# A change to a kernel

A Trainium2 kernel in raw Bass. Each change is traced through the code before it is run; then its result is given, and at the end why.

## The inputs

From the reference program:

~~~python
D_MODEL = 1024
BATCH = 1
SEQ = 512
DEPTH = 1
CTX_LEN = 256
GRID_W = 64
N_SUBLAYERS = 3
D_FF = 2816
FFN_HALF = 0.5
GLA_HEADS = 4
GLA_DK = 64
GLA_DV = 128
GLA_GATE_RANK = 16
GLA_GATE_NORMALIZER = 16.0
HGRN_HEADS = 4
HGRN_DK = 128
HGRN_DV = 128
GLA_QK = GLA_HEADS * GLA_DK
GLA_V = GLA_HEADS * GLA_DV
HGRN_K = HGRN_HEADS * HGRN_DK
HGRN_V = HGRN_HEADS * HGRN_DV
MIX_WIDTH = GLA_V + HGRN_V
IN_SPLITS = (GLA_QK, GLA_QK, GLA_V, GLA_V, GLA_GATE_RANK, GLA_GATE_RANK, HGRN_K, HGRN_K, HGRN_K, HGRN_V, HGRN_V)
IN_WIDTH = sum(IN_SPLITS)
CHUNK = 32
LN_EPS = 1e-5
NORM_EPS = 1e-6
POS_THETA = 10000.0
DN_ALPHA = (2.0 * DEPTH) ** 0.25
DN_BETA = (8.0 * DEPTH) ** -0.25
kernel_name = "hybrid_gla_hgrn2_dit_layer"
_drawn_inputs = setup_inputs
def setup_inputs(seed: int = 0) -> dict:
    key = jax.random.key(seed)
    ks = jax.random.split(key, 24)
    f32 = jnp.float32
    def w(k, shape, fan_in, scale=1.0):
        return jax.random.normal(k, shape, f32) * (scale * fan_in ** -0.5)
    def noise(k, shape, scale):
        return jax.random.normal(k, shape, f32) * scale
    n_mod = 3 * N_SUBLAYERS
    return {
        "x": jax.random.normal(ks[0], (BATCH, SEQ, D_MODEL), f32),
        "c": jax.random.normal(ks[1], (BATCH, D_MODEL), f32),
        "ctx": jax.random.normal(ks[2], (BATCH, CTX_LEN, D_MODEL), f32),
        "c_ctx": jax.random.normal(ks[3], (D_MODEL,), f32),
        "w_ada": w(ks[4], (DEPTH, D_MODEL, n_mod * D_MODEL), D_MODEL, 0.5),
        "b_ada": noise(ks[5], (DEPTH, n_mod * D_MODEL), 0.02),
        "ln_gain": 1.0 + noise(ks[6], (DEPTH, N_SUBLAYERS, D_MODEL), 0.05),
        "ln_bias": noise(ks[7], (DEPTH, N_SUBLAYERS, D_MODEL), 0.02),
        "ffn1_w_in": w(ks[8], (DEPTH, D_MODEL, 2 * D_FF), D_MODEL),
        "ffn1_w_out": w(ks[9], (DEPTH, D_FF, D_MODEL), D_FF, DN_BETA),
        "w_mix_in": w(ks[10], (DEPTH, D_MODEL, IN_WIDTH), D_MODEL),
        "gla_a2_fwd": w(ks[11], (DEPTH, GLA_GATE_RANK, GLA_QK), GLA_GATE_RANK),
        "gla_a2_bwd": w(ks[12], (DEPTH, GLA_GATE_RANK, GLA_QK), GLA_GATE_RANK),
        "gla_a_bias_fwd": noise(ks[13], (DEPTH, GLA_QK), 0.1),
        "gla_a_bias_bwd": noise(ks[14], (DEPTH, GLA_QK), 0.1),
        "hgrn_lb_logits": noise(ks[15], (2, DEPTH + 1, HGRN_K), 0.1),
        "gla_norm_gain": 1.0 + noise(ks[16], (DEPTH, GLA_DV), 0.05),
        "hgrn_norm_gain": 1.0 + noise(ks[17], (DEPTH, HGRN_DV), 0.05),
        "w_mix_out": w(ks[18], (DEPTH, MIX_WIDTH, D_MODEL), MIX_WIDTH, DN_BETA),
        "ffn2_w_in": w(ks[19], (DEPTH, D_MODEL, 2 * D_FF), D_MODEL),
        "ffn2_w_out": w(ks[20], (DEPTH, D_FF, D_MODEL), D_FF, DN_BETA),
    }
def setup_inputs(seed=0):
    import zlib
    import numpy as np
    out = dict(_drawn_inputs(seed))
    spreads = {}
    factors = {'ctx': 7.275,
     'c_ctx': 8.0,
     'b_ada': 5.222,
     'gla_a2_fwd': 3.587,
     'gla_a_bias_fwd': 8.0,
     'gla_a_bias_bwd': 8.0,
     'hgrn_lb_logits': 8.0,
     'gla_norm_gain': 8.0,
     'hgrn_norm_gain': 8.0}
    for name, (base, spread) in spreads.items():
        noise = np.random.default_rng([zlib.crc32(name.encode()), seed]).standard_normal(out[name].shape)
        drawn = base * np.exp(spread * noise) if base else spread * noise
        out[name] = jnp.asarray(drawn.astype(out[name].dtype))
    for name, factor in factors.items():
        out[name] = (out[name] * factor).astype(out[name].dtype)
    return out
~~~

## The kernel

This version passes the check below. Parts that the changes do not touch are left out, as marked.

~~~python
import itertools
from contextlib import ExitStack
import concourse.bass as bass
from concourse import mybir
F32 = mybir.dt.float32
F32R = mybir.dt.float32r
I32 = mybir.dt.int32
ALU = mybir.AluOpType
ACT = mybir.ActivationFunctionType
P = 128
D = 1024
KT = D // P
FF = 2816
CTX, SEQ = 256, 512
TOK = CTX + SEQ
TT = TOK // 128
TC, TL = CTX // P, SEQ // P
# ... lines 18 to 21 left out
W = 512
ALPHA = 2.0 ** 0.25
C_GQ, C_GK, C_GV, C_GG, C_LR = 0, 256, 512, 1024, 1536
C_RQ, C_RFF, C_RFB, C_RI, C_RG = 1568, 2080, 2592, 3104, 3616
R_BADA, R_GBIAS, R_LB, R_GAIN, R_C = 0, 72, 76, 92, 96
N_CONST, N_ROWS = 94, 112
SLOT = 8 * 256
ADA_FIRST, ADA_BLOCKS, ADA_SLOTS = 8, 36, 6
ADA_SEQ = [0, 4, 1, 5, 2, 6, 3, 7, 8, 9, 10, 11, 20, 21, 22, 23, 24, 12, 16, 13, 17,
           25, 26, 27, 28, 29, 30, 31, 32, 33, 34, 35, 14, 18, 15, 19]
BY_PRODUCTS = 12
# ... lines 33 to 39 stand in the diff
SEVEN_LOADED = {"P1": (0, 0), "P3": (1, 1), "P2": (1, 0)}
WEIGHT_SUMS = ("P5", "P7", "P6", "P4")
LAST_ORDER = [(0, 0), (0, 1), (1, 0), (2, 0), (1, 1), (2, 1)]
FIRST_TURN = (5, 0)
# ... lines 44 to 48 left out
def weight_jobs():
    jobs = []
    def ffn(tag):
        for part, tiles in enumerate(FFN_PARTS[tag]):
# ... lines 53 to 66 left out
    ffn("L2")
    return jobs
JOBS = weight_jobs()
JOB = {key: i for i, key in enumerate(JOBS)}
def last_out_job(key):
    tag, part, half, _ = key
    return JOB["mo", half, 1] if tag == "M" else JOB[tag, "out", part, half, len(OUT_STEPS[FFN_PARTS[tag][part]]) - 1]
L2_FIRST = JOB["L2", "in", 0, 0]
def slot_of(i):
    if i < L2_FIRST:
# ... lines 77 to 82 stand in the diff
    return ADA_SEQ[m] >= 20
def by_sums(m):
    return m >= BY_PRODUCTS
def has_ada_block(key):
    _, kind, part, x, *step = key
    return (part or x >= 2) if kind == "in" else step[0] < 2
ADA_JOBS = [i for i in L1_JOBS if has_ada_block(JOBS[i])]
def ada_of(i):
    m = ADA_FIRST + ADA_JOBS.index(i) if i in ADA_JOBS else None
    return m if m is not None and m < ADA_BLOCKS else None
def late_turn(i):
    return JOBS[i][:2] == ("L1", "out") and ada_of(i) is not None
def counted(keys):
# ... lines 96 to 102 stand in the diff
Y = counted(out_keys("L1") + out_keys("C") + [("M", 0, half, i) for half, i in MERGED_ORDER] + out_keys("L2"))
LAST_TILE = {"L1": TL - 1, "C": TC - 1, "M": TL - 1, "L2": TL - 1}
YS = counted([key for key in Y if key[3] != LAST_TILE[key[0]]])
HID = counted([(tag, part, j) for tag in ("L1", "C", "L2") for part, n in enumerate(FFN_PARTS[tag]) for j in range(n)])
PRE = counted([("ctx", 0, i) for i in range(TC)] + [("lat", 1, i) for i in range(TL)]
              + [("ctx", 1, i) for i in range(TC)] + [("lat", 2, i) for i in range(TL)])
POST = counted([("lat", 0, i) for i in range(TL)] + [("ctx", 0, i) for i in range(TC)]
               + [("lat", s, i) for s in (1, 2) for i in range(TL)])
STAT = counted([("pre", "lat", 0, i) for i in range(TL)] + [("pre", "ctx", 0, i) for i in range(TC)]
               + [("post", "lat", 0, i) for i in range(TL)] + [("pre", "lat", 1, i) for i in range(TL)]
# ... lines 113 to 134 left out
def build(nc, t, out):
    with ExitStack() as ctx:
        def sb(name, shape, dt=F32, where=ctx):
            return where.enter_context(nc.sbuf_tensor(name, shape, dt))
# ... lines 139 to 144 stand in the diff
        h_lo = sb("h_lo", [P, KT, TOK], F32R)
        xl = sb("xl", [P, TL, D])
        ident = sb("ident", [P, P])
        ones = sb("ones", [P, P])
        cols = sb("cols", [P, N_ROWS])
        mods = sb("mods", [P, 72, 2])
        scale1 = sb("scale1", [P, KT, 2])
        lb = sb("lb", [P, 2, 4])
        lb1 = sb("lb1", [P, 2, 4])
        small = sb("small", [P, 32])
# ... lines 155 to 161 stand in the diff
        eps_ln = sb("eps_ln", [P, 1])
        eps_rms = sb("eps_rms", [P, 1])
        smask = sb("smask", [P, SEQ], mybir.dt.bfloat16)
        amask = sb("amask", [P, 2, P], I32)
        a2 = [sb(f"a2_{d}", [96, 256], F32R) for d in range(2)]
        dn = [sb(f"dn{d}", [P, NH]) for d in range(2)]
        fq = [sb(f"fq{d}", [P, NH]) for d in range(2)]
# ... lines 169 to 175 stand in the diff
            w_lo = [sb(f"w_lo{s}", [P, SLOT], F32R, s0) for s in range(2)]
            gain_bias_b = sb("gain_bias_b", [P, 2, D], F32, s0)
            gate_b = sb("gate_b", [P, D], F32, s0)
            xn = sb("xn", [P, D], F32, s0)
            hfull0 = sb("hfull", [P, KT, P], F32, s0)
            with ExitStack() as s3:
                xc = sb("xc", [P, TC, D], F32, s3)
                glu = sb("glu", [P, 2, W], F32, s3)
# ... lines 184 to 193 left out
                    hid_lat = [sb(f"hid_{x}_lat", [P, 11, W], F32R, s1) for x in ("hi", "lo")]
                    gate_lat = sb("gate_lat", [KT, P], F32, s1)
                with ExitStack() as s1:
                    hid_ctx = [sb(f"hid_{x}_ctx", [P, 22, CTX], F32R, s1) for x in ("hi", "lo")]
                    gate_ctx = sb("gate_ctx", [KT, P], F32, s1)
                with ExitStack() as s1:
                    between_h = [sb(f"h_full{i}", [P, KT, P], F32, s1) for i in range(1, TL)]
                    between_xn = sb("xn_other", [P, D], F32, s1)
                    between_sq = sb("x_squares", [P, D], F32, s1)
                    w_hi3, w_lo3 = (sb(f"w_{x}3", [P, SLOT], F32R, s1) for x in ("hi", "lo"))
# ... lines 204 to 206 left out
            with ExitStack() as s3:
                w_hi.append(sb("w_hi2", [P, SLOT], F32R, s3))
                sb("glu_place", [P, 2, W], F32, s3)
# ... lines 210 to 212 left out
        gain_b, bias_b = gain_bias_b[:, 0, :], gain_bias_b[:, 1, :]
        for block in (xc, gain_bias_b):
            ada_slots.append(block[:, :, :].rearrange("p a (b c) -> p (a b) c", c=256))
        left_hi = (h_hi[:, 0:4, SEQ:TOK], h_hi[:, 4:8, SEQ:TOK], h_lo[:, 0:4, 0:256])
# ... lines 217 to 226 stand in the diff
            for kind, (dst, dt) in (("raw", (v_raw, F32)), ("hi", (v_hi, F32R)), ("lo", (v_lo, F32R))):
                for s in range(2):
                    dst.append(sb(f"half_{kind}{s}", [P, SLOT // 2], dt, s2))
                    beside.append(sb(f"beside_{kind}{s}", [P, SLOT // 2], F32, s2))
            X0, L, K, EX = (b[:, 0:TOK] for b in beside[0:4])
            CS = [b[:, TOK:TOK + CTX] for b in beside[0:2]]
            B, C = (beside[4][:, i * SEQ:(i + 1) * SEQ] for i in range(2))
# ... lines 234 to 261 left out
        def x_of(what, i):
            return xl[:, i, :] if what == "lat" else xc[:, i, :]
# ... lines 264 to 267 left out
        def gate_spread(queue, n, tiles_before):
            queue.wait_ge(s_gate_row, 16 * (n + 1))
            queue.wait_ge(s_yev, tiles_before)
            row = gate_dram[n:n + 1].rearrange("o k c -> o (k c)")
            queue.dma_start(gate_b[:, :], row.broadcast_to([P, D])).then_inc(s_gate, 16)
# ... lines 273 to 293 left out
        def h_cols(q):
            what, _, i = list(PRE)[q]
            c0 = (0 if what == "lat" else SEQ) + i * P
            return slice(c0, c0 + P)
        def y_bank(key):
            tag, part, half, i = key
# ... lines 300 to 340 left out
        def left_sign(p):
            return -1.0 if p == "P6" else 1.0
        def left_sums(p, s):
            if p == "P5":
                return sum(SEVEN_STEPS[:s + 1])
            return 11 + (2 * s + ("P6", "P3").index(p) + 1 if p in ("P6", "P3") else 7 + s)
        def halves(row):
            return row.rearrange("p (a b) -> p a b", b=256)
# ... lines 349 to 355 stand in the diff
                return SEVEN_STEPS[key[3]] * W
            if key[1:2] == ("out",):
                return out_k(key[0], key[2], key[4])[1] * W
            return {"LR": KT * 32, "mix": SLOT // 2, "early": SLOT // 2}.get(key[0], SLOT)
        def weights(i):
            narrow, s = JOBS[i][0] in ("mix", "early"), slot_of(i)
            raw, hi, lo = (v_raw, v_hi, v_lo) if narrow else (w_raw, w_hi, w_lo)
            if JOBS[i] == ("LR",):
                return (raw[i % 2][:, 0:KT * 32],) + tuple(x[s][:, 0:KT * 96] for x in (hi, lo))
# ... lines 365 to 371 stand in the diff
            if JOBS[i] != ("LR",):
                return raw, hi, lo
            raw = raw.rearrange("p (k c) -> p k c", c=32).unsqueeze(2).to_broadcast([P, KT, 3, 32])
            return (raw,) + tuple(x.rearrange("p (k u c) -> p k u c", u=3, c=32) for x in (hi, lo))
        def waits_for_tails(i):
            return JOBS[i] in (("mo", 1, 0), ("mo", 0, 1))
# ... lines 378 to 381 left out
        s_x = [sem(f"x{i}_loaded") for i in range(TL)]
# ... lines 383 to 389 left out
        s_w = [sem(f"first_weight_pieces{pair}_loaded") for pair in range(4)]
        s_whi = [sem(f"first_weights{j}_hi_pieces_ready") for j in range(3)]
        s_wlo = [sem(f"first_weights{j}_lo_pieces_ready") for j in range(2)]
        s_third = [sem(f"third_weight_pieces{pair}_loaded") for pair in range(4)]
# ... lines 394 to 398 left out
        s_fturned = sem("first_tokens_turned")
        s_xnT = sem("first_turned_tokens_taken")
        s_fada = sem("first_ada_products_done")
        s_frow = sem("first_ada_rows_taken")
# ... lines 403 to 409 stand in the diff
        s_ada_first = [sem(f"ada_slot{i}_loaded") for i in range(ADA_SLOTS)]
        s_ada_loaded = sem("ada_loaded")
        s_ada_done = sem("ada_products_done")
# ... lines 413 to 420 left out
        s_own = sem("vector_chain")
        s_scale = sem("scale_ready")
        s_stat = sem("stats_ready")
# ... lines 424 to 431 left out
        s_gb = sem("gain_bias_loaded")
# ... lines 433 to 436 left out
        s_xnew = sem("x_updated")
# ... lines 438 to 442 left out
        s_yev = sem("output_tile_added")
# ... lines 444 to 494 left out
        s_kept = sem("early_sums_kept")
        s_joined = sem("sums_joined")
# ... lines 497 to 522 left out
            return 2 * g + d + 1
        def exps(g, d, which):
            return 4 * (n2(g, d) - 1) + which
        block = ctx.enter_context(nc.Block())
# ... lines 527 to 535 stand in the diff
                    tag, _, part, j = key
                    c0 = (sum(FFN_PARTS[tag][:part]) + j) * P
                    src = w2i if tag == "L2" else w1i
                    dst = raw.rearrange("p (k u c) -> p k u c", u=2, c=P)
                    for u in range(2):
                        sp.dma_start(dst[:, :, u, :], src[:, :, u * FF + c0:u * FF + c0 + P]).then_inc(s_loaded[s], 16)
                    return
                if key[1:2] == ("seven",):
                    k0, kk = seven_k(key[3])
                    if key[2] in WEIGHT_SUMS:
                        sp.wait_ge(s_wsum, 16 * WEIGHT_SUMS.index(key[2]) + 16)
                        src = w_sums[WEIGHT_SUMS.index(key[2])]
                    else:
                        row, half = SEVEN_LOADED[key[2]]
                        src = w2o[:, 11 * row:11 * row + 11, half * W:(half + 1) * W]
                    for a, b in ((0, 2), (2, kk)):
                        sp.dma_start(raw[:, a:b, :], src[:, k0 + a:k0 + b, :]).then_inc(s_loaded[s], 16)
                    return
                if key[1:2] == ("out",):
                    tag, _, part, half, step = key
# ... lines 556 to 570 left out
                for a, b in ((0, mid), (mid, kk))[:pieces]:
                    sp.dma_start(dst[:, a:b, :], src[:, k0 + a:k0 + b, c0:c0 + width]).then_inc(s_loaded[s], 16)
            def gain_bias(s):
                for dst, name in ((gain_b, "ln_gain"), (bias_b, "ln_bias")):
                    sp.dma_start(dst[:, :], t[name][s:s + 1, :].broadcast_to([P, D])).then_inc(s_gb, 16)
            def tokens(i):
                sp.dma_start(xl[:, i, :], t["x"][i * P:(i + 1) * P, :]).then_inc(s_x[i], 16)
            tokens(0)
            sp.dma_start(pcol[:, :], t["k_pcol"]).then_inc(s_pcol, 16)
            tokens(1)
            for row, n, name in ((R_BADA, 72, "b_ada"), (R_LB, 16, "hgrn_lb_logits"), (R_GAIN, 1, "gla_norm_gain"),
                                 (R_GAIN + 1, 1, "hgrn_norm_gain")):
                sp.dma_start(rows[row:row + n, :], t[name]).then_inc(s_const, 16)
            for i in range(2, TL):
                tokens(i)
            for pair in range(4):
                for m in (2 * pair, 2 * pair + 1):
                    if m >= ADA_SLOTS:
                        sp.wait_ge(s_fada, m + 1 - ADA_SLOTS)
                    b = ADA_SEQ[m]
                    sp.dma_start(ada_slot(m)[:, :, :], wad[:, :, b * 256:(b + 1) * 256]).then_inc(s_ada_first[m % ADA_SLOTS], 16)
# ... lines 592 to 596 left out
            sp.dma_start(ones[:, :], t["k_ones"]).then_inc(s_ones, 16)
            sp.dma_start(smask[:, :], t["k_smask"][:, 0:SEQ]).then_inc(s_ones, 16)
            for pair in range(4):
                for j in (2, 3):
                    if pair < 3:
                        sp.wait_ge(s_wlo[j - 2], pair + 1)
                    else:
                        sp.wait_ge(s_lo[slot_of(j - 2)], 1)
# ... lines 605 to 609 left out
            sp.wait_ge(s_fada, ADA_SLOTS)
            for j in range(TC):
                sp.dma_start(xc[:, j, :], t["ctx"][j * P:(j + 1) * P, :]).then_inc(s_ctx, 16)
            gain_bias(0)
            for i in range(4, len(JOBS)):
                key = JOBS[i]
                if key == ("mo", 0, 1):
                    sp.wait_ge(s_ld, n2(len(GROUPS) - 1, 1))
                    sp.wait_ge(s_kf, FG[len(GROUPS) - 1, 1] + 1)
                load(i, 1 if key == ("mo", 1, 0) else 2)
                if key == ("mo", 0, 1):
                    sp.wait_ge(s_exp, exps(len(GROUPS) - 1, 1, 3))
                    sp.dma_start(weights(i - 1)[0].rearrange("p (k c) -> p k c", c=W)[:, 2:4, :],
                                 wmo[:, 2:4, W:D]).then_inc(s_loaded[(i - 1) % 2], 16)
                if key == ("mo", 1, 1):
                    sp.wait_ge(s_o, ATT[len(GROUPS) - 1, 0, KT - 1] + 1)
# ... lines 626 to 628 left out
                if key == ("L2", "in", 0, 6):
                    sp.wait_ge(s_xnew, POST["lat", 1, TL - 1] + 1)
# ... lines 631 to 636 left out
        def _(pool):
# ... lines 638 to 674 left out
            for ab in range(2):
                i = JOB["V", 1, ab]
                pool.wait_ge(s_lo[slot_of(i)], USES[i] + 1)
            nc.gpsimd.memset(CS[0][:, CTX - 1:CTX], 0.0).then_inc(s_attz, 1)
            nc.gpsimd.memset(CS[1][:, 0:1], 0.0).then_inc(s_attz, 1)
            def plus_one(g, name):
# ... lines 681 to 683 left out
                nc.gpsimd.tensor_scalar(buf, buf, BIG, 1.0, ALU.min, ALU.add).then_inc(s_sc, 1)
# ... lines 685 to 696 left out
            def copy_weights(p, source):
                pool.dma_start(sum_dram[WEIGHT_SUMS.index(p)], source).then_inc(s_wcopy, 16)
            def add_weights(p, source):
                pool.dma_start(sum_dram[WEIGHT_SUMS.index(p)], source, accum_op=ALU.add, max_dma_last_dim=8192).then_inc(s_wsum, 16)
# ... lines 701 to 736 left out
        def _(act):
            own = [0]
            def link(ins):
                own[0] += 1
                ins.then_inc(s_own_act, 1)
                act.wait_ge(s_own_act, own[0])
            def wait_done(i):
                act.wait_ge(s_done[slot_of(i)], USES[i] + 1)
            def split_hi(i):
                if i >= len(JOBS):
                    return
                s, n = slot_of(i), USES[i]
                raw, hi, _ = split_views(i)
# ... lines 750 to 756 stand in the diff
                    act.wait_ge(s_tailu, n2(len(GROUPS) - 1, 1))
                nc.scalar.activation(hi, raw, ACT.Copy).then_inc(s_hi[s], 1)
            def std_of(what, stream, s, a, b):
                act.wait_ge(s_stat, STAT[what, stream, s, b - 1] + 1)
                c = stat_col(stream, 0)
                nc.scalar.activation(std[:, c + a:c + b], mv[:, c + a:c + b, 1], ACT.Sqrt, bias=eps_ln[:, :]
                                     ).then_inc(s_std, 1)
# ... lines 764 to 770 stand in the diff
            def modulate(q, k0=0, k1=KT, last=False):
                what, s, i = list(PRE)[q]
                v = 1 if what == "ctx" else 0
                act.wait_ge(s_scale, 4 + s)
# ... lines 775 to 779 left out
                for k in range(k0, k1):
                    ins = nc.scalar.activation(h_full(q)[:, k, :], ps[:, turn_banks(q)[k // 4], (k % 4) * P:(k % 4 + 1) * P],
                                               ACT.Identity, bias=mods[:, (3 * s + 1) * KT + k, v:v + 1],
                                               scale=scale1[:, k, v:v + 1])
# ... lines 784 to 820 left out
            def left_high(p, s):
                n = seven_number(p, s)
                if n == 2:
                    wait_done(JOB["L2", "in", 0, 21])
                if n >= 3:
                    wait_done(SEVEN_FIRST + n - 3)
                if p in ("P5", "P6", "P3", "P7"):
                    act.wait_ge(s_left, left_sums(p, s))
                else:
                    act.wait_ge(s_hf, HID["L2", 0, (10 if p == "P1" else 21)] + 1)
                nc.scalar.activation(left_slot(p, s)[0], left(p, s), ACT.Copy, scale=left_sign(p)).then_inc(s_lefthi, 1)
# ... lines 832 to 835 left out
            def keep(p, tile):
                if tile:
                    wait_done(JOB["L2", "seven", p, 2])
                else:
                    act.wait_ge(s_seven, SEVEN.index(p) + 1)
                nc.scalar.activation(early_sum[p, tile], seven_bank(p, tile), ACT.Copy).then_inc(s_kept, 1)
            def last_ffn():
                for j in range(22):
# ... lines 844 to 853 left out
                    nc.scalar.activation(glu[:, j % 2, :], ps[:, hidden_bank("L2", 0, j), :], ACT.Silu).then_inc(s_silu, 1)
                    between("L2", j)
                nc.scalar.preload_act_table_set("sqrt_and_others")
                for n in range(3 * len(SEVEN)):
                    p, s = JOBS[SEVEN_FIRST + n][2:]
                    if n in (3, 6, 9):
                        keep(SEVEN[n // 3 - 1], 1)
# ... lines 861 to 871 stand in the diff
                        std_of("pre", "ctx", 0, 0, TC)
                    if b in (5, 6):
                        modulate(PRE["ctx", 0, b - 5])
                        high_part(PRE["ctx", 0, b - 5])
# ... lines 876 to 920 left out
            def first_weights_hi(j, pair):
                raw, hi, _ = weights(j)
# ... lines 923 to 927 left out
                nc.scalar.activation(hi[:, c], raw[:, c], ACT.Copy).then_inc(s_whi[j] if pair < 3 else s_hi[slot_of(j)], 1)
# ... lines 929 to 941 left out
            for pair in range(4):
# ... lines 943 to 946 left out
                for k in (2 * pair, 2 * pair + 1):
                    if k >= 2:
                        act.wait_ge(s_hk, k - 1)
                    link(nc.scalar.activation(mod_k[:, k % 2, :], xnT[:, k, :], ACT.Identity, bias=mods[:, KT + k, 0:1],
                                              scale=scale1[:, k, 0:1]))
# ... lines 952 to 972 left out
            def v_tile(v, tile):
                bank = tile - TC if tile >= TC else TL + tile
# ... lines 975 to 1006 left out
            def gla_abs(g, d):
                act.wait_ge(s_z, Z[g, d] + 1)
                act.wait_ge(s_ld, n2(g, d) - 1)
                bias = cols[:, R_GBIAS + 2 * d + g:R_GBIAS + 2 * d + g + 1]
# ... lines 1011 to 1042 left out
            def inverse_rms(g):
                for hd, _, _ in heads_of(g):
                    act.wait_ge(s_ms, hd + 1)
                    nc.scalar.activation(squares_of(hd), ps[:, ms_bank(g, hd), :], ACT.Ln, bias=eps_rms[:, :],
                                         scale=1.0 / P).then_inc(s_lnms, 1)
# ... lines 1048 to 1181 left out
        def _(dve):
            own = [0]
            def link(ins):
                own[0] += 1
                ins.then_inc(s_own, 1)
                dve.wait_ge(s_own, own[0])
            def wait_done(i):
                dve.wait_ge(s_done[slot_of(i)], USES[i] + 1)
            def split_lo(i):
# ... lines 1191 to 1193 left out
                raw, hi, lo = split_views(i)
# ... lines 1195 to 1197 left out
                nc.vector.tensor_tensor(lo, raw, hi.bitcast(F32), ALU.subtract).then_inc(s_lo[s], 1)
# ... lines 1199 to 1217 left out
            def ada_out(m):
                dve.wait_ge(s_ada_turned, m + 1 - ADA_FIRST)
                b, n = ADA_SEQ[m], 1 if for_latent_alone(m) else 2
                bias = cols[:, 2 * b:2 * b + 2].unsqueeze(2).to_broadcast([P, 2, n])
                turned = ada_sums_ps[:, :, 0:n, 0] if by_sums(m) else ada_ps[:, :, 0:n]
                nc.vector.tensor_tensor(mods[:, 2 * b:2 * b + 2, 0:n], turned, bias, ALU.add
                                        ).then_inc(s_ada_out, 1)
            def statistics(what, stream, s, i):
                x, c = x_of(stream, i), stat_col(stream, i)
                for h in range(2):
                    ins = nc.vector.bn_stats(stats[:, 6 * h:6 * h + 6], x[:, h * W:(h + 1) * W])
# ... lines 1229 to 1241 stand in the diff
                link(nc.vector.reciprocal(rstd[:, c:c + 1], std[:, c:c + 1]))
            def normalize(stream, s, i):
                q, c, x = PRE[stream, s, i], stat_col(stream, i), x_of(stream, i)
                reciprocal_std("pre", stream, s, i)
# ... lines 1246 to 1249 left out
                nc.vector.tensor_scalar(x_norm(q), x, mv[:, c, 0:1], rstd[:, c:c + 1], ALU.subtract, ALU.mult
# ... lines 1251 to 1259 left out
            def low_part(q):
                dve.wait_ge(s_hhi, q + 1)
                nc.vector.tensor_tensor(h_lo[:, :, h_cols(q)], h_full(q), h_hi[:, :, h_cols(q)].bitcast(F32),
                                        ALU.subtract).then_inc(s_h, 1)
            def post_center(stream, s, i):
                c, x = stat_col(stream, i), x_of(stream, i)
                dve.wait_ge(s_gb, 32 * (s + 1))
                link(nc.vector.scalar_tensor_tensor(out=x, in0=x, scalar=mv[:, c, 0:1], in1=gain_b[:, :],
                                                    op0=ALU.subtract, op1=ALU.mult))
            def post_scale(stream, s, i):
                c, x = stat_col(stream, i), x_of(stream, i)
                reciprocal_std("post", stream, s, i)
                nc.vector.scalar_tensor_tensor(out=x, in0=x, scalar=rstd[:, c:c + 1], in1=bias_b[:, :],
                                               op0=ALU.mult, op1=ALU.add).then_inc(s_xnew, 1)
                dve.wait_ge(s_xnew, POST[stream, s, i] + 1)
            def add_output(key, gate):
                tag, part, half, i = key
                x = x_of("ctx" if tag == "C" else "lat", i)[:, half * W:(half + 1) * W]
                bank = ps[:, y_bank(key), :]
# ... lines 1279 to 1284 left out
                if tag in ("C", "M"):
                    c = stat_col("ctx" if tag == "C" else "lat", i)
                    ins = nc.vector.scalar_tensor_tensor(out=x, in0=x, scalar=ALPHA, in1=bank, op0=ALU.mult, op1=ALU.add,
                                                         accum_out=sums[:, c, half:half + 1])
# ... lines 1289 to 1292 left out
                ins.then_inc(s_yev, 1)
            def post_mean(tag, stream, i):
                c = stat_col(stream, i)
                dve.wait_ge(s_yev, Y[tag, 0, 1, i] + 1)
                nc.vector.tensor_scalar(mv[:, c, 0:1], sums[:, c, 0:1], sums[:, c, 1:2], 1.0 / D, ALU.add, ALU.mult
                                        ).then_inc(s_stat, 1)
# ... lines 1299 to 1302 left out
            def post_finish(stream, s, i):
                c, x = stat_col(stream, i), x_of(stream, i)
                nc.vector.scalar_tensor_tensor(out=x, in0=x, scalar=rstd[:, c:c + 1], in1=bias_b[:, :],
                                               op0=ALU.mult, op1=ALU.add, accum_out=sums[:, c, 2:3]).then_inc(s_xnew, 1)
                dve.wait_ge(s_xnew, POST[stream, s, i] + 1)
                nc.vector.tensor_scalar(mv[:, c, 0:1], sums[:, c, 2:3], 1.0 / D, None, ALU.mult).then_inc(s_stat, 1)
            def scale_of(s):
# ... lines 1310 to 1312 left out
                nc.vector.tensor_scalar(scale1[:, :, 0:n], mods[:, 24 * s:24 * s + 8, 0:n], 1.0, None,
                                        ALU.add).then_inc(s_scale, 1)
            def ffn(tag, gate):
# ... lines 1316 to 1319 left out
                for part, tiles in enumerate(FFN_PARTS[tag]):
                    for j in range(tiles):
# ... lines 1322 to 1330 left out
                        nc.vector.tensor_tensor(hf, ps[:, hidden_bank(tag, part, j) + 1, 0:n], hf, ALU.mult).then_inc(s_hf, 1)
# ... lines 1332 to 1366 left out
            def left_low(p, s):
                n = seven_number(p, s)
                dve.wait_ge(s_lefthi, n + 1)
                hi, lo = left_slot(p, s)
                nc.vector.scalar_tensor_tensor(out=lo, in0=left(p, s), scalar=left_sign(p), in1=hi.bitcast(F32), op0=ALU.mult,
                                               op1=ALU.subtract).then_inc(s_leftlo, 1)
            def split_both_lo(n):
                if n < 3 * len(SEVEN):
                    left_low(*JOBS[SEVEN_FIRST + n][2:])
                    split_lo(SEVEN_FIRST + n)
            def left_sum(p, s, a, b):
                dve.wait_ge(s_left, left_sums("P6" if p in ("P3", "P7") else "P5", s))
                nc.vector.tensor_tensor(left(p, s), left(a, s), left(b, s), ALU.subtract).then_inc(s_left, 1)
            def left_n2(s):
                dve.wait_ge(s_leftlo, seven_number("P1", s) + 1)
                left_sum("P6", s, "P1", "P5")
            def left_s4(s):
                dve.wait_ge(s_leftlo, seven_number("P5", s) + 1)
                left_sum("P3", s, "P2", "P6")
            def left_s3(s):
                dve.wait_ge(s_leftlo, seven_number("P3", s) + 1)
                left_sum("P7", s, "P6", "P4")
            def product_done(p, tile):
                if tile:
                    wait_done(JOB["L2", "seven", p, 2])
# ... lines 1392 to 1403 stand in the diff
                if p == "P4":
# ... lines 1405 to 1417 stand in the diff
                    if j >= 20:
                        split_both_lo(j - 20)
                    elif j:
                        split_lo(i + 2)
                    wait_done(i)
                    dve.wait_ge(s_silu, idx + 1)
                    nc.vector.tensor_tensor(hid_last[:, j, :], ps[:, hidden_bank("L2", 0, j) + 1, :], glu[:, j % 2, :], ALU.mult
                                            ).then_inc(s_hf, 1)
                    if j >= 11:
                        dve.wait_ge(s_hf, idx + 1)
                        nc.vector.tensor_tensor(hid_last[:, j - 11, 256:512], hid_last[:, j - 11, 256:512],
                                                hid_last[:, j, 256:512], ALU.subtract).then_inc(s_left, 1)
# ... lines 1430 to 1457 stand in the diff
                        dve.wait_ge(s_ctx, 32)
                        for i in range(TC):
                            statistics("pre", "ctx", 0, i)
# ... lines 1461 to 1467 left out
                if tag == "C":
                    if 1 <= b <= 4:
                        if b == 1:
                            dve.wait_ge(s_yev, Y["L1", 1, 1, TL - 1] + 1)
# ... lines 1472 to 1493 left out
            def first_weights_lo(j, pair):
                raw, hi, lo = weights(j)
# ... lines 1496 to 1498 left out
                else:
                    dve.wait_ge(s_hi[slot_of(j)], USES[j] + 1)
                ins = nc.vector.tensor_tensor(lo[:, c], raw[:, c], hi[:, c].bitcast(F32), ALU.subtract)
                if pair == 3:
                    ins.then_inc(s_lo[slot_of(j)], 1)
# ... lines 1504 to 1512 left out
            def first_modulation(pair):
                dve.wait_ge(s_fpair, pair + 1)
                dst = mods[:, 0:16, :].rearrange("p (u b j) v -> p u b j v", u=2, b=4)[:, :, pair, :, :]
                bias = cols[:, 0:16].rearrange("p (u b j) -> p u b j", u=2, b=4)[:, :, pair, :]
# ... lines 1517 to 1519 left out
                nc.vector.tensor_scalar(scale1[:, 2 * pair:2 * pair + 2, :], mods[:, 2 * pair:2 * pair + 2, :], 1.0, None,
                                        ALU.add).then_inc(s_scale, 1)
# ... lines 1522 to 1528 left out
            nc.vector.tensor_tensor(quad_sum[:, :], quad_sum[:, :], ident[:, 3 * CHUNK:3 * CHUNK + 2],
                                    ALU.add).then_inc(s_quad, 1)
# ... lines 1531 to 1544 left out
            raw, hi, _ = weights(0)
            nc.vector.tensor_copy(hi[:, 0:512], raw[:, 0:512]).then_inc(s_whi[0], 1)
# ... lines 1547 to 1610 left out
            def gla_min(g, d):
                dve.wait_ge(s_abs, Z[g, d] + 1)
                dve.wait_ge(s_tail, n2(g, d) - 1)
                bias = cols[:, R_GBIAS + 2 * d + g:R_GBIAS + 2 * d + g + 1]
# ... lines 1615 to 1737 left out
            for g in range(len(GROUPS) - 1):
                gla, nxt, gla_next, gla_before = GROUPS[g][0] == "G", g + 1, GROUPS[g + 1][0] == "G", g and GROUPS[g - 1][0] == "G"
                first, second = heads_of(g)[0][0], heads_of(g)[-1][0]
# ... lines 1741 to 1868 left out
        def _(pe):
# ... lines 1870 to 1875 left out
            def project(i, width, c, m, cells, k0=0, k1=KT):
                hi, lo = (x.rearrange("p (k c) -> p k c", c=width) for x in weights(i)[1:])
# ... lines 1878 to 1925 left out
            def hidden_free(tag, part, j):
                idx = HID[tag, part, j]
                if (tag, part) == ("L2", 0) and j <= 2:
                    pe.wait_ge(s_hf, idx - j)
                    pe.wait_ge(s_yev, Y[(("M", 0, 0, 1), ("M", 0, 0, 3), ("M", 0, 1, 3))[j]] + 1)
# ... lines 1931 to 1941 left out
                pe.wait_ge(s_yev, Y[tag, part, 0, 0] if j else max(Y[tag, part, 0, 0] - TL, 0))
            def hidden(tag, part, j, a, n, last=True, middle=None):
# ... lines 1944 to 1955 left out
                if last:
                    ins.then_inc(s_done[slot_of(i)], 1)
            def out_half(tag, part, half, b):
                tiles = FFN_PARTS[tag][part]
# ... lines 1960 to 1963 left out
                for s in range(steps):
                    i = JOB[tag, "out", part, half, s]
                    k0, kk = out_k(tag, part, s)
                    hi, lo = (x.rearrange("p (k c) -> p k c", c=W) for x in weights(i)[1:])
                    ready(i)
                    for tile in range(n_tiles):
                        if s == 0:
                            if half == 0:
                                pe.wait_ge(s_hf, base + (tiles if y_bank((tag, part, 0, tile)) in
                                                         (2 * ((tiles - 1) % 2), 2 * ((tiles - 1) % 2) + 1) else tiles - 1))
                            else:
                                pe.wait_ge(s_hf, base + tiles)
                                if tag != "C":
                                    pe.wait_ge(s_yev, Y[tag, part, 1, 0] - (3 if tile == 3 else 4))
# ... lines 1978 to 1985 left out
                        if tile == n_tiles - 1:
                            ins.then_inc(s_done[slot_of(i)], 1)
# ... lines 1988 to 1993 left out
                return b
            def seven_free(p, tile):
                if p == "P1" and tile == 0:
# ... lines 1997 to 2006 stand in the diff
                hi, lo = weights(i)[1:]
                left_h, left_l = left_slot(p, s)
                ready(i)
# ... lines 2010 to 2012 left out
                bank = SEVEN_BANKS[SEVEN_SUM[p]][tile]
# ... lines 2014 to 2017 left out
                if tile:
                    ins.then_inc(s_done[slot_of(i)], 1)
# ... lines 2020 to 2039 left out
            def between(tag, b):
# ... lines 2041 to 2053 left out
                if tag == "L2" and b == 8:
                    pe.wait_ge(s_yev, Y["M", 0, 1, 2] + 1)
# ... lines 2056 to 2065 left out
            def first_pair_turn(pair):
                pe.wait_ge(s_quad, 1)
                pe.wait_ge(s_frow, 2 * pair + 2)
                pe.wait_ge(s_stat, STAT["pre", "lat", 0, TL - 1] + 1)
# ... lines 2070 to 2086 left out
            def first_products(j, *ks):
# ... lines 2088 to 2096 left out
                if ks[-1] == KT - 1:
                    ins.then_inc(s_done[slot_of(i)], 1)
# ... lines 2099 to 2144 left out
            for v in range(2):
                a_b = [JOB["V", v, ab] for ab in range(2)]
                for tiles in (range(TC, TT), range(TC)):
                    for ab, i in enumerate(a_b):
                        hi, lo = (x.rearrange("p (k c) -> p k c", c=W) for x in weights(i)[1:])
                        ready(i)
                        for tile in tiles:
                            bank = tile - TC if tile >= TC else TL + tile
# ... lines 2153 to 2235 left out
            def attention(g, d, hd):
                _, p0, pn = heads_of(g)[[h[0] for h in heads_of(g)].index(hd)]
                rows_h = slice(p0, p0 + pn)
                bank = att_bank(g, hd)
# ... lines 2240 to 2275 left out
            def updates(g, d):
                pe.wait_ge(s_kt, n2(g, d))
                for j in range(5):
                    slot = 0 if j < 2 else j - 1
# ... lines 2280 to 2321 left out
            for g in range(len(GROUPS) - 1):
                gla, nxt, gla_next, gla_before = GROUPS[g][0] == "G", g + 1, GROUPS[g + 1][0] == "G", g and GROUPS[g - 1][0] == "G"
                first, second = heads_of(g)[0][0], heads_of(g)[-1][0]
# ... lines 2325 to 2377 left out
            def merged_product(key, tiles):
                i = JOB[key]
                half, k0, n = (0, 2 * key[1], 2) if key[0] == "early" else (key[1], 4 * key[2], 4)
                hi, lo = (x.rearrange("p (k c) -> p k c", c=W) for x in weights(i)[1:])
                ready(i)
                for tile in tiles:
                    bank = y_bank(("M", 0, half, tile))
# ... lines 2385 to 2479 left out
~~~

## The check

Each version is built for the chip and then run in the instruction-level simulator with its race detector on. The run must end, and the outputs must be finite and agree with the reference within bounds. A version can fail by a data race, a semaphore race, a deadlock, NaN or inf, wrong values, a read of memory that it has not written, or a refusal by the build. The simulator fills memory that was never written with NaN and refuses most reads of bytes that still belong to an earlier tile. The race detector takes semaphore waits and drains, with what follows from them, as order. Queue order serves between TensorE's matmuls and transposes, except in the row-tile case below; on another engine it does not order a compute instruction's write after an earlier compute instruction's read, whatever the distance. It also counts as data races, when nothing orders them, two engines on one PSUM bank and 32-partition quadrant, reads included; two matmuls from different row tiles of one tiling mode into one bank and quadrant; and two Pool instructions in which different Q7 cores both read or both write the same 16 partitions, the cores being counted from each operand's start partition. A wait on an engine's compute instruction covers its earlier compute instructions. Most reads of SBUF or PSUM bytes last written under another tensor's name are refused, padding included.

## Change 1, to the kernel above

~~~diff
--- before.py
+++ after.py
@@ -33,7 +33,7 @@
 GROUPS = [("G", 0), ("G", 1), ("H", 0), ("H", 1), ("H", 2), ("H", 3)]
 FFN_PARTS = {"L1": (11, 11), "C": (22,), "L2": (22,)}
 OUT_STEPS = {11: (3, 4, 4), 22: (4, 4, 4, 4, 3, 3)}
-SEVEN = ("P1", "P5", "P3", "P6", "P2", "P7", "P4")
+SEVEN = ("P1", "P5", "P6", "P3", "P7", "P2", "P4")
 SEVEN_STEPS = (4, 4, 3)
 SEVEN_BANKS = {"X": (4, 5), "Y": (6, 7), "Z": (0, 1)}
 SEVEN_SUM = {"P1": "X", "P6": "X", "P7": "X", "P4": "X", "P5": "Y", "P3": "Y", "P2": "Z"}
@@ -77,6 +77,16 @@
         return 2 if JOBS[i] == ("mo", 1, 1) else i % 2
     return ((L2_FIRST + 1) % 2, L2_FIRST % 2, 2)[(i - L2_FIRST - 1) % 3] if i > L2_FIRST else 3
 SEVEN_FIRST = JOB["L2", "seven", SEVEN[0], 0]
+def raw_of(i):
+    first = SEVEN_FIRST % 2
+    return (1 - first, first, 2)[(i - SEVEN_FIRST - 1) % 3] if i > SEVEN_FIRST else i % 2
+def raw_users(i):
+    return [j for j in range(4, i + 1) if raw_of(j) == raw_of(i)]
+RAW_LOADS = [len(raw_users(i)) for i in range(len(JOBS))]
+RAW_BEFORE = [max([j for j in range(i) if raw_of(j) == raw_of(i)], default=None) for i in range(len(JOBS))]
+EARLY = {"P3": "P6", "P7": "P5", "P2": "P1"}
+KEPT = ("P1", "P5", "P6")
+JOINED = ("P3", "P7", "P2")
 USES = [sum(slot_of(j) == slot_of(i) for j in range(i)) for i in range(len(JOBS))]
 L1_JOBS = [i for i, key in enumerate(JOBS) if key[0] == "L1"]
 def for_latent_alone(m):
@@ -96,7 +106,7 @@
     return {key: i for i, key in enumerate(keys)}
 def out_keys(tag):
     if tag == "L2":
-        return [(tag, 0, half, i) for half, tiles in ((1, (0, 1)), (0, (0, 1)), (1, (2, 3)), (0, (2, 3))) for i in tiles]
+        return [(tag, 0, half, i) for half, tiles in ((1, (0, 1)), (1, (2, 3)), (0, (0, 1)), (0, (2, 3))) for i in tiles]
     tiles = TC if tag == "C" else TL
     return [(tag, part, half, i) for part in range(len(FFN_PARTS[tag])) for half in range(2) for i in range(tiles)]
 MERGED_ORDER = [(0, 0), (1, 0), (0, 1), (1, 1), (0, 2), (1, 2), (0, 3), (1, 3)]
@@ -139,6 +149,8 @@
         def sem(name):
             return ctx.enter_context(nc.semaphore(name))
         sb("h_offset", [P, 88])
+        with ExitStack() as sh:
+            third_raw = sb("third_raw", [P, KT, TOK], F32, sh)[:, 0:4, 0:W]
         h_hi = sb("h_hi", [P, KT, TOK], F32R)
         with ExitStack() as sh:
             kept_sums = sb("kept_sums", [P, KT, TOK], F32, sh)
@@ -155,7 +167,6 @@
         c_cols = sb("c_cols", [P, KT, CHUNK])
         quad_sum = sb("quad_sum", [P, 2])
         stats = sb("stats", [P, 12])
-        last_stats = sb("last_stats", [P, TL, 12])
         mv = sb("mv", [P, TL + TC, 2])
         std = sb("std", [P, TL + TC])
         rstd = sb("rstd", [P, TL + TC])
@@ -169,7 +180,7 @@
         fu = [sb(f"fu{d}", [P, NH]) for d in range(2)]
         em = [sb(f"em{d}", [P, 1]) for d in range(2)]
         dec = [sb(f"dec{d}", [P, TL]) for d in range(2)]
-        sb("w_offset", [P, 118])
+        sb("w_offset", [P, 166])
         with ExitStack() as s0:
             w_raw = [sb(f"w_raw{s}", [P, SLOT], F32, s0) for s in range(2)]
             w_hi = [sb(f"w_hi{s}", [P, SLOT], F32R, s0) for s in range(2)]
@@ -217,10 +228,11 @@
         left_lo = (h_lo[:, 0:4, SEQ:TOK], h_lo[:, 4:8, SEQ:TOK], h_lo[:, 4:8, 0:256])
         early_sum = {("P1", tile): glu[:, tile, :].rearrange("p (a b) -> p a b", b=256) for tile in range(2)}
         early_sum.update({(p, tile): kept_sums[:, k + 2 * tile:k + 2 * tile + 2, 256:SEQ]
-                          for p, k in (("P5", 0), ("P3", 4)) for tile in range(2)})
+                          for p, k in (("P5", 0), ("P6", 4)) for tile in range(2)})
         sums = small[:, 0:3 * (TL + TC)].rearrange("p (a b) -> p a b", b=3)
         mod_k = hfull0[:, :, :].rearrange("p (a b) c -> p a (b c)", a=2)
         first_row = glu[:, 0, :]
+        last_sq = hfull0[:, :, :].rearrange("p a b -> p (a b)")
         first_xn = xn[:, :], hfull0[:, :, :].rearrange("p a b -> p (a b)")
         with ExitStack() as s2:
             v_raw, v_hi, v_lo, beside = [], [], [], []
@@ -349,7 +361,7 @@
         def seven_bank(p, tile):
             return halves(ps[:, SEVEN_BANKS[SEVEN_SUM[p]][tile], :])
         def output_of(p):
-            return {"P2": (0, 0), "P6": (0, 1), "P4": (1, 0), "P7": (1, 1)}[p]
+            return {"P2": (0, 0), "P3": (0, 1), "P4": (1, 0), "P7": (1, 1)}[p]
         def weight_size(i):
             key = JOBS[i]
             if key[1:2] == ("seven",):
@@ -365,7 +377,9 @@
             if JOBS[i][1:2] == ("seven",):
                 p, step = JOBS[i][2:]
                 hi, lo = (x[s][:, 0:weight_size(i)].rearrange("p (k c) -> p k c", c=W) for x in (hi, lo))
-                return raw[i % 2][:, 0:weight_size(i)].rearrange("p (k c) -> p k c", c=W), hi, lo
+                if raw_of(i) == 2:
+                    return third_raw[:, 0:SEVEN_STEPS[step], :], hi, lo
+                return raw[raw_of(i)][:, 0:weight_size(i)].rearrange("p (k c) -> p k c", c=W), hi, lo
             return tuple(x[:, 0:weight_size(i)] for x in (raw[i % 2], hi[s], lo[s]))
         def split_views(i):
             raw, hi, lo = weights(i)
@@ -403,7 +417,7 @@
         s_fpair = sem("first_ada_pair_turned")
         s_fout = sem("first_ada_pair_evacuated")
         s_hk = sem("first_h_tile_ready")
-        s_loaded = [sem(f"slot{s}_loaded") for s in range(2)]
+        s_loaded = [sem(f"slot{s}_loaded") for s in range(3)]
         s_hi = [sem(f"slot{s}_hi_ready") for s in range(4)]
         s_lo = [sem(f"slot{s}_lo_ready") for s in range(4)]
         s_done = [sem(f"slot{s}_products_done") for s in range(4)]
@@ -527,9 +541,13 @@
         @block.sync
         def _(sp):
             def load(i, pieces=2):
-                key, s = JOBS[i], i % 2
+                key, s, before = JOBS[i], raw_of(i), RAW_BEFORE[i]
                 raw = weights(i)[0]
-                sp.wait_ge(s_lo[slot_of(i - 2)], USES[i - 2] + 1)
+                if before is None:
+                    before = SEVEN_FIRST - 1
+                    sp.wait_ge(s_done[slot_of(before)], USES[before] + 1)
+                else:
+                    sp.wait_ge(s_lo[slot_of(before)], USES[before] + 1)
                 if key[0] == "V" and key[1] == 0:
                     pass
                 if key[1:2] == ("in",):
@@ -750,7 +768,7 @@
                 if i == 3:
                     act.wait_ge(s_fourth, 128)
                 else:
-                    act.wait_ge(s_loaded[i % 2], 32 * (i // 2 - 1))
+                    act.wait_ge(s_loaded[raw_of(i)], 32 * RAW_LOADS[i])
                 if n:
                     act.wait_ge(s_done[s], n)
                 if waits_for_tails(i):
@@ -764,7 +782,7 @@
             def centred_std(what, stream, s, i):
                 c, n = stat_col(stream, i), STAT[what, stream, s, i]
                 act.wait_ge(s_stat, n + 1)
-                link(nc.scalar.activation(between_sq[:, :], x_of(stream, i), ACT.Square, bias=mv[:, c, 0:1], scale=-1.0,
+                link(nc.scalar.activation(last_sq if (what, s) == ("post", 2) else between_sq[:, :], x_of(stream, i), ACT.Square, bias=mv[:, c, 0:1], scale=-1.0,
                                           accum_out=mv[:, c, 1:2]))
                 nc.scalar.activation(std[:, c:c + 1], mv[:, c, 1:2], ACT.Sqrt, bias=eps_ln[:, :], scale=1.0 / D
                                      ).then_inc(s_std, 1)
@@ -861,11 +879,8 @@
                     split_both_hi(n + 2)
                     if n in (2, 5, 8):
                         keep(p, 0)
-                    if n == 17:
-                        for i in range(2):
-                            std_of("post", "lat", 2, i, i + 1)
-                for i in range(2, TL):
-                    std_of("post", "lat", 2, i, i + 1)
+                for i in range(TL):
+                    centred_std("post", "lat", 2, i)
             def between(tag, b):
                 if tag == "L1":
                     if b == 4:
@@ -1229,13 +1244,6 @@
                 link(ins)
                 nc.vector.bn_aggr(mv[:, c, :], stats[:, :]).then_inc(s_stat, 1)
                 dve.wait_ge(s_stat, STAT[what, stream, s, i] + 1)
-            def half_statistics(i, h):
-                dve.wait_ge(s_yev, Y["L2", 0, h, i] + 1)
-                ins = nc.vector.bn_stats(last_stats[:, i, 6 * h:6 * h + 6], xl[:, i, h * W:(h + 1) * W])
-                if not h:
-                    link(ins)
-                    nc.vector.bn_aggr(mv[:, i, :], last_stats[:, i, :]).then_inc(s_stat, 1)
-                    dve.wait_ge(s_stat, STAT["post", "lat", 2, i] + 1)
             def reciprocal_std(what, stream, s, i):
                 c = stat_col(stream, i)
                 dve.wait_ge(s_std, STD[what, stream, s, i])
@@ -1392,12 +1400,11 @@
                 else:
                     dve.wait_ge(s_seven, SEVEN.index(p) + 1)
             def join(p, tile):
-                early = {"P6": "P3", "P2": "P1", "P7": "P5"}[p]
                 product_done(p, tile)
-                dve.wait_ge(s_kept, 2 * ("P1", "P5", "P3").index(early) + tile + 1)
-                y = early_sum[early, tile]
-                nc.vector.tensor_tensor(y, y, seven_bank(p, tile), ALU.add if p == "P2" else ALU.subtract
-                                        ).then_inc(s_joined, 1)
+                dve.wait_ge(s_kept, 2 * KEPT.index(EARLY[p]) + tile + 1)
+                y, bank = early_sum[EARLY[p], tile], seven_bank(p, tile)
+                a, b = (bank, y) if p == "P3" else (y, bank)
+                nc.vector.tensor_tensor(y, a, b, ALU.add if p == "P2" else ALU.subtract).then_inc(s_joined, 1)
             def add_joined(p, tile):
                 rows, half = output_of(p)
                 i, c = 2 * rows + tile, slice(half * W, (half + 1) * W)
@@ -1405,13 +1412,26 @@
                     product_done(p, tile)
                     y = seven_bank(p, tile)
                 else:
-                    dve.wait_ge(s_joined, 2 * ("P6", "P2", "P7").index(p) + tile + 1)
-                    y = early_sum[{"P6": "P3", "P2": "P1", "P7": "P5"}[p], tile]
+                    dve.wait_ge(s_joined, 2 * JOINED.index(p) + tile + 1)
+                    y = early_sum[EARLY[p], tile]
                 dve.wait_ge(s_gate, 16 * GATE["lat", 2] + 16)
                 x = halves(xl[:, i, c])
                 link(nc.vector.tensor_tensor(y, y, halves(gate_b[:, c]), ALU.mult))
-                nc.vector.scalar_tensor_tensor(out=x, in0=x, scalar=ALPHA, in1=y, op0=ALU.mult, op1=ALU.add).then_inc(s_yev, 1)
-                half_statistics(i, half)
+                nc.vector.scalar_tensor_tensor(out=x, in0=x, scalar=ALPHA, in1=y, op0=ALU.mult, op1=ALU.add,
+                                               accum_out=sums[:, i, half:half + 1]).then_inc(s_yev, 1)
+                if not half:
+                    dve.wait_ge(s_yev, Y["L2", 0, 0, i] + 1)
+                    nc.vector.tensor_scalar(mv[:, i, 0:1], sums[:, i, 0:1], sums[:, i, 1:2], 1.0 / D, ALU.add, ALU.mult
+                                            ).then_inc(s_stat, 1)
+            def last_center(i):
+                dve.wait_ge(s_stat, STAT["post", "lat", 2, i] + 1)
+                dve.wait_ge(s_gb, 32 * 3)
+                dve.wait_ge(s_xnew, POST["lat", 2, i])
+                link(nc.vector.scalar_tensor_tensor(out=xn[:, :], in0=xl[:, i, :], scalar=mv[:, i, 0:1], in1=gain_b[:, :],
+                                                    op0=ALU.subtract, op1=ALU.mult))
+                reciprocal_std("post", "lat", 2, i)
+                nc.vector.scalar_tensor_tensor(out=xl[:, i, :], in0=xn[:, :], scalar=rstd[:, i:i + 1], in1=bias_b[:, :],
+                                               op0=ALU.mult, op1=ALU.add).then_inc(s_xnew, 1)
             def last_ffn():
                 for j in range(22):
                     i, idx = JOB["L2", "in", 0, j], HID["L2", 0, j]
@@ -1430,28 +1450,23 @@
                 for n in range(3 * len(SEVEN)):
                     p, s = JOBS[SEVEN_FIRST + n][2:]
                     before = SEVEN[n // 3 - 1]
-                    if s == 0 and before in ("P6", "P2", "P7") and n:
+                    split_both_lo(n + 2)
+                    if s == 0 and n and before in JOINED:
                         join(before, 1)
+                        add_joined(before, 0)
                         add_joined(before, 1)
-                    split_both_lo(n + 2)
                     if n in (1, 2, 3):
                         left_n2(n - 1)
                         left_s4(n - 1)
-                    if n in (7, 8, 9):
-                        left_s3(n - 7)
-                    if s == 2 and p in ("P6", "P2", "P7"):
+                    if n in (8, 9, 10):
+                        left_s3(n - 8)
+                    if s == 2 and p in JOINED:
                         join(p, 0)
-                        add_joined(p, 0)
-                    if n == 16:
-                        for i in range(2):
-                            post_center("lat", 2, i)
-                    if n == 18:
-                        for i in range(2):
-                            post_scale("lat", 2, i)
+                for i in range(2):
+                    last_center(i)
                 for tile in range(2):
                     add_joined("P4", tile)
-                    post_center("lat", 2, 2 + tile)
-                    post_scale("lat", 2, 2 + tile)
+                    last_center(2 + tile)
             def between(tag, b):
                 if tag == "L1":
                     if b == 3:
@@ -1997,10 +2012,10 @@
                     pe.wait_ge(s_hf, HID["L2", 0, 21])
                 if p == "P2" and tile == 0:
                     pe.wait_ge(s_hf, HID["L2", 0, 21] + 1)
-                if p in ("P6", "P3"):
-                    pe.wait_ge(s_kept, (2 if p == "P3" else 0) + tile + 1)
-                if p in ("P7", "P4"):
-                    pe.wait_ge(s_joined, (4 if p == "P4" else 0) + tile + 1)
+                if p in ("P6", "P3", "P7"):
+                    pe.wait_ge(s_kept, 2 * ("P6", "P3", "P7").index(p) + tile + 1)
+                if p == "P4":
+                    pe.wait_ge(s_joined, 2 * JOINED.index("P7") + tile + 1)
             def seven_products(p, s, tile):
                 i = JOB["L2", "seven", p, s]
                 k0, kk = seven_k(s)
~~~

### Trace

1. The hunks, in order.
- `SEVEN` becomes P1, P5, P6, P3, P7, P2, P4.
- `raw_of`, `raw_users`, `RAW_LOADS`, `RAW_BEFORE`, `EARLY`, `KEPT` and `JOINED` are added.
- `out_keys("L2")`: half 1 of all four tiles now comes first.
- `third_raw` is placed at the address of `h_hi`.
- `last_stats` goes; `w_offset` is 118 -> 166.
- `early_sum` names P6 where it named P3; `last_sq` views `hfull0`.
- `output_of`: (0,1) now belongs to P3.
- `weights`, `s_loaded`, `load` and `split_hi` use three raw buffers.
- `centred_std` serves the last norm; ACT's tail calls it for four tiles.
- `half_statistics` goes; `last_center` is added; `join`, `add_joined` and the DVE loop are rewritten.
- `seven_free` has new PSUM waits.

2. Space. `last_stats` held 4*12*4 = 192 bytes per partition; `w_offset` grows by 48*4 = 192. `third_raw` sits in an `ExitStack` that closes before `h_hi` of equal size is allocated. No growth, and the addresses after `w_offset` are kept.

3. Raw indices. Let F = `SEVEN_FIRST`, f = F%2. `raw_of` gives F: f, F+1: 1-f, F+2: f, F+3: 2, F+4: 1-f, F+5: f, F+6: 2. Below F it is i%2, which `raw[i % 2]` for the other jobs still matches. `RAW_LOADS` counts jobs from 4: i=4 gives 1, i=5 gives 1, i=6 gives 2, as `i // 2 - 1` gave. Each seven load issues two DMAs of 16, so 32 per load on its own semaphore.
`RAW_BEFORE`: F+1 -> F-1, F+2 -> F, F+3 -> None, F+4 -> F+1, F+5 -> F+2, F+6 -> F+3. The load waits for `s_lo` of that job, whose subtract follows the ACT `hi` copy, so both raw readers are done. The next load on a semaphore also follows the full earlier count, so no count can be met by a mixture.

4. Can `third_raw` overwrite live `h_hi`? It covers k 0:4, columns 0:512, the latent tokens. `left_hi` uses `h_hi` columns 512:768 only. The load of F+3 waits `s_done[slot_of(before)], USES[before] + 1` with before = F-1, the job ("L2","in",0,21), the last matmul to read latent `h_hi`. `low_part`'s DVE reads came before `s_h` and PE. The bytes read by ACT and DVE under the name `third_raw` are written by the DMA under that name. F+3 has 4 k-blocks (step 0), F+6 again 4; step 1 has 4, step 2 has 3: with period 3 the third buffer always holds step 0, and the slice 0:4 fits. Closed.

5. Does the new order give the same algebra? Assume the banks accumulate, as `SEVEN_SUM` indicates (flags at 2014-2017 are left out). X holds P1, then P1+P6, then P1+P6+P7, then +P4. Y holds P5, then P5+P3. Before: (0,1) = early(P5+P3) - X(P1+P6). After: `a, b = (bank, y) if p == "P3"` gives Y(P5+P3) - early(P1+P6). (1,1) = early(P5) - X(P1+P6+P7), (0,0) = early(P1)+Z, (1,0) = X. The same sums; each join has one PSUM input.

6. Bank reuse. ACT keeps tile 0 at n = 2, 5, 8 and tile 1 at n = 3, 6, 9: P1, P5, P6, so `s_kept` runs 1..6. P6 onto X waits 1+tile, P3 onto Y 3+tile, P7 onto X 5+tile: each the keep of the bank's previous sum. P4 waits `s_joined` 2*1+tile+1 = 3, 4. Joins: P3 tile 0 at n=11, tile 1 at n=12; P7 at 14 and 15; P2 at 17 and 18. So 3 and 4 are P7's reads of banks 4 and 5. Y is not written after P3. Tile 0 and tile 1 use different banks, so a read of one during the other's matmuls does not collide. The Trainium skill's PSUM page makes bank and quadrant the unit, and these waits are by bank.

7. The left operands. `left_s3` runs at n = 8, 9, 10, after `split_both_lo(10)`, `(11)`, `(12)`. It waits for P3's number + 1 = 10, 11, 12; `s_leftlo` has had 11, 12, 13 increments issued. Whichever of P3's or P6's place is overwritten, P6's numbers 6..8 lie earlier, so the wait covers both. `s_left` reaches 11+6 = 17 at n=3, then 18, 19, 20, matching `left_sums("P7", s)` = 18+s. P7's splits are numbers 12..14, done at n = 10..12, each after its sum. P6's splits, n = 4..6, follow its sums at n = 1..3.

8. Does moving `split_both_lo(n + 2)` before the join close a cycle? At n=12 it needs ACT's number 14, which waits for product 11 (P3, step 2); that needs `s_kept` 3, 4, not a join. At n=15 product 14 (P7) needs `s_kept` 5, 6. At n=18 product 17 (P2) needs only Z and `s_hf`. P4's products need joins at n = 14 and 15, before n=18. Loads: F+14 waits for the lo split of F+11, made at n=9. F+6 (P6) waits `s_wsum` 48; Pool's order of sums follows `WEIGHT_SUMS`, with its details left out. No cycle in the printed lines.

9. `s_yev` order. DVE issues `add_joined` for P3 tiles 0, 1 (half 1, tiles 0, 1), P7 (half 1, tiles 2, 3), P2 (half 0, tiles 0, 1), P4 (half 0, tiles 2, 3). This is exactly the new `out_keys`. `if not half` therefore comes second for every tile, and its wait on Y["L2",0,0,i]+1 orders both `sums` entries before the mean.

10. Is the new `accum_out` sound? x and y are [P,2,256] and `accum_out` is [P,1]. `add_output` uses the same form with two-dimensional operands. One value per partition over all 512 elements is what the mean needs; the Trainium skill does not say how a three-dimensional pattern is folded, though an accumulator per partition suggests the whole stream. This remains a small doubt.
Sum * 1/D is the mean; `centred_std` squares (mean - x), sums into `mv[:, c, 1:2]`, and takes Sqrt with scale 1/D plus eps. That matches the variance.

11. Does ACT's Square into `last_sq` race? `hfull0` was last read by DVE's `low_part`; ACT has since waited on later DVE increments such as `s_stat`. The four squares are separated by `link`. `hfull0` and `xn` lie in `s0` before `s3`, so `s3` and nested `s1` tensors do not share their bytes. `s_std` gets one increment per tile, four as before, so `STD` thresholds hold.

12. `last_center`. It writes `xn` after `dve.wait_ge(s_xnew, POST["lat", 2, i])`, which covers the preceding tile's read of `xn`. PE's old transposes from `xn` precede the hidden sums DVE has consumed. `xl` is overwritten after `reciprocal_std`, whose `s_std` wait covers ACT's read of `xl`; DVE's own read is behind `link`. Gain and bias are waited for with 96 = 3*32. Tiles 0 and 1 wait for ACT's tail, which starts after its loop and needs nothing from tiles 2 and 3 first. Tile 2's mean is issued after `last_center(1)`, and ACT asks for it third. No deadlock.

13. Weighing. No fault was found. The riskiest access is the DMA into `third_raw` over `h_hi`, closed by `sp.wait_ge(s_done[slot_of(before)], USES[before] + 1)`. The doubts left are the three-dimensional `accum_out` and unseen start flags. The forecast is a pass.

Verdict before the run: it passes the check (chance of passing: 84 in 100).

### Result

The version passed the check. It also gave the right result on a Trainium2 chip.

## Why change 1 passed

A near version failed with a data race:

~~~text
RaceCondition: Single-core race (core 0)
WRITE(xn) without proper synchronization with prior op READ(xn) which is DVE instruction #1124, but this WRITE is only synchronized with DVE instructions through #1123.
[cut]
~~~

From that version to this one:

~~~diff
--- before.py
+++ after.py
@@ -1427,4 +1427,5 @@
                 dve.wait_ge(s_stat, STAT["post", "lat", 2, i] + 1)
                 dve.wait_ge(s_gb, 32 * 3)
+                dve.wait_ge(s_xnew, POST["lat", 2, i])
                 link(nc.vector.scalar_tensor_tensor(out=xn[:, :], in0=xl[:, i, :], scalar=mv[:, i, 0:1], in1=gain_b[:, :],
                                                     op0=ALU.subtract, op1=ALU.mult))
~~~

The easiest place to break was `last_center`, which this change adds. All four tiles pass through one buffer: the first `scalar_tensor_tensor` writes `xn[:, :]`, and the second reads it as `in0` and increments `s_xnew`. `link` orders write before read within a tile, but the closing read carries no `link`.

The line that orders that read before the next tile's write is `dve.wait_ge(s_xnew, POST["lat", 2, i])`. Being a zero-based index, `POST` here counts the updates before tile i, so the wait includes the preceding tile's read.

The near version lacks only this line, and the message reports WRITE(xn) after READ(xn) by DVE #1124, covered only through #1123. The pair is likely tile 0's closing read and tile 1's first write, with #1123 the linked reciprocal, since the two `last_center` calls follow directly. Before tiles 2 and 3, the `link` in `add_joined` already covers the earlier read.

The deciding rule is in the check's statement: on an engine other than TensorE, queue order does not order a compute instruction's write after an earlier compute instruction's read.

The other large risk, the DMA into `third_raw` over `h_hi`, is held by `sp.wait_ge(s_done[slot_of(before)], USES[before] + 1)` with `before = SEVEN_FIRST - 1`.

The trace in hindsight. Step 12 decided it: it says the `s_xnew` wait "covers the preceding tile's read of `xn`", which is exactly the pair that the near version left open. Step 13 ranked the `third_raw` load as riskiest and named its wait; both accesses were closed.

The pass on simulator and chip settles step 10's doubt about `accum_out` over [P,2,256] operands and step 5's assumption that the banks accumulate across products.

Step 7 left the place that `left_s3` overwrites open, step 8 left Pool's order of sums unseen, and the claims about earlier readers of `hfull0` and `xn` in steps 11 and 12 rest partly on left-out lines.

To carry over. When a change sends successive tiles through one scratch buffer on the Vector engine, check that a semaphore wait or an explicit drain separates each tile's last read from the next tile's first write. A `link` on the write alone does not order the read that follows it before the next tile's write.
